# A change to a kernel

A Trainium2 kernel in Tile for eight cores. Each change is traced through the code before it is run; then its result is given, and at the end why.

## The inputs

From the reference program:

~~~python
D_MODEL = 2048
BATCH = 1
SEQ = 512
DEPTH = 1
P_DIM = 256
CONV_CH = 1024
CONV_WIDTH = 31
ATTN_HEADS = 8
ATTN_HEAD_DIM = 64
ATTN_V_DIM = 2 * ATTN_HEAD_DIM
Q_BLOCK = 128
N_BRANCHES = 2
PEER_HEADS = 8
PEER_N_KEYS = 128
PEER_N_EXPERTS = PEER_N_KEYS * PEER_N_KEYS
PEER_KEY_DIM = 256
PEER_HALF = PEER_KEY_DIM // 2
PEER_TOPK = 16
TOKEN_BLOCK = 128
LN_EPS = 1e-5
ALPHA = (2.0 * DEPTH) ** 0.25
BETA = (8.0 * DEPTH) ** -0.25
COL_CONV = 2 * CONV_CH
COL_Q = ATTN_HEADS * 2 * ATTN_HEAD_DIM
COL_K = ATTN_HEADS * 2 * ATTN_HEAD_DIM
COL_V = ATTN_HEADS * ATTN_V_DIM
COL_GATE = N_BRANCHES * D_MODEL
IN_COLS = COL_CONV + COL_Q + COL_K + COL_V + COL_GATE
SPLITS = (COL_CONV, COL_CONV + COL_Q, COL_CONV + COL_Q + COL_K, COL_CONV + COL_Q + COL_K + COL_V)
kernel_name = "hybrid_conv_diffattn_peer_deepnorm"
~~~

## The kernel

This version passes the check below. Parts that the changes do not touch are left out, as marked.

~~~python
import math
import concourse.bass as bass
import concourse.tile as tile
from concourse import mybir
BF = mybir.dt.bfloat16
F16 = mybir.dt.float16
F32 = mybir.dt.float32
U32 = mybir.dt.uint32
ACT = mybir.ActivationFunctionType
ALU = mybir.AluOpType
AXX = mybir.AxisListType.X
GROUPS = [list(range(8))]
ALL = ("core_a", "core_b", "hbm")
ALPHA = 2.0 ** 0.25
LAM_INIT = 0.8 - 0.6 * math.exp(0.0)
EPS = 1e-5
KB = 1024
ND = 3
def input_shard_spec():
    return {
# ... lines 21 to 32 left out
        "ple_w_proj": (None, None, ALL),
        "ple_w_gate": (None, None, ALL),
        "ple_b_gate": (None, ALL),
    }
def kernel(tc, ins, outs):
    with tc.sbuf_pool(name="big", bufs=1) as big, tc.sbuf_pool(name="sm", bufs=1) as sm, \
            tc.psum_pool(name="ps", bufs=1) as psp:
        with tc.manual_schedule(engines={mybir.EngineType.SP, mybir.EngineType.PE}):
# ... lines 41 to 47 stand in the diff
            inc = cc.remote_dma_broadcast_einops(out, in_, remote_sem=cc.sems[0], **pat)
            cc.wait_inc(cc.sems[0], inc, acquire=[out])
    O_UT, O_W, O_A, O_B, O_C, O_E, O_US = 0, 48 * KB, 112 * KB, 128 * KB, 144 * KB, 160 * KB, 176 * KB
    def bt(shape, dt, name, off):
        return big.tile(shape, dt, name=name, offset=off)
    def mm_ps(name="mm", shape=(128, 512), dt=F32):
        return psp.tile(list(shape), dt, name=name, tag="mm", bufs=4)
    def tr_ps(shape, dt, name="tr"):
        return psp.tile(list(shape), dt, name=name, tag="tr", bufs=2)
    def sm_ps(shape, dt, name="smp"):
        return psp.tile(list(shape), dt, name=name, tag="smp", bufs=2)
    def ts(out, in0, s1, op0, s2=None, op1=ALU.bypass):
        return V.tensor_scalar(out=out, in0=in0, scalar1=s1, scalar2=s2, op0=op0, op1=op1)
    idb = sm.tile([128, 128], BF, name="idb")
    G.memset(idb[:], 0.0)
    G.affine_select(out=idb[:], in_=idb[:], compare_op=ALU.not_equal, fill=1.0, base=0, pattern=[[-1, 128]], channel_multiplier=1)
    xn = bt([128, 4, 2048], BF, "xn", O_A)
    def load_x(b):
# ... lines 66 to 71 stand in the diff
    lamv = sm.tile([128, 4, 64], BF, name="lamv")
    def load_small():
        for j, nm in ((0, "conv_dw_b"), (1, "conv_ln_g"), (2, "conv_ln_b"), (3, "attn_subln_g")):
            SY.dma_start(out=vecs[:, j:j + 1], in_=ins[nm][0].rearrange("(p o) -> p o", o=1))
        for j, nm in enumerate(("attn_lambda_q1", "attn_lambda_k1", "attn_lambda_q2", "attn_lambda_k2")):
            SY.dma_start(out=lamv[:, j, :], in_=ins[nm][0:1, :].to_broadcast([128, 64]))
        for br in range(2):
            SY.dma_start(
                out=vecs[:, 8 + 2 * br:10 + 2 * br],
                in_=ins["b_gate"][0, bass.ds(pid * 256 + 2048 * br, 256)].rearrange("(m p) -> p m", p=128),
            )
        for j, nm in ((4, "ln1_g"), (6, "ln1_b"), (12, "ple_b_gate")):
            SY.dma_start(out=vecs[:, j:j + 2], in_=ins[nm][0].rearrange("(m p) -> p m", p=128))
    w_in = ins["w_in"][0].rearrange("(k p) c -> p k c", p=128)
    wsl = {}
    woff = {"q": 16, "k": 20, "v": 24, "a": 28, "g": 32}
    for nm, c0 in (("a", 0), ("g", 1024), ("q", 2048), ("k", 3072), ("v", 4096)):
        t = bt([128, 16, 128], BF, "w" + nm, O_W + woff[nm] * KB)
        SY.dma_start(out=t[:], in_=w_in[:, :, bass.ds(pid * 128 + c0, 128)])
        wsl[nm] = t
        if nm == "a":
            load_x(2)
            load_x(3)
        if nm == "k":
            load_small()
    wgt = []
    for br in range(2):
        t = bt([128, 16, 256], BF, f"wgt{br}", O_W + (36 + 8 * br) * KB)
        SY.dma_start(out=t[:], in_=w_in[:, :, bass.ds(pid * 256 + (5120 + 2048 * br), 256)])
        wgt.append(t)
    def slot(i):
        return i * 4 * KB if i < 12 else O_US + (i - 12) * 4 * KB
# ... lines 104 to 108 left out
        SY.dma_start(out=us[:], in_=ins["peer_u"][0, bass.ds(pid * 2048 + i * 128, 128), :])
        us_tiles.append(us)
    xc = bt([128, 4, 256], BF, "xc", O_C + 4 * KB)
    SY.dma_start(out=xc[:], in_=ins["x"][0, :, bass.ds(pid * 256, 256)].rearrange("(b p) c -> p b c", p=128))
    keys = sm.tile([128, 2, 128], BF, name="keys")
    SY.dma_start(out=keys[:], in_=ins["peer_sub_keys"][0, 0].rearrange("c n d -> n c d"))
# ... lines 115 to 117 left out
    wq = bt([128, 16, 256], BF, "wqp", O_E + 8 * KB)
    load_us(0)
    load_us(1)
    SY.dma_start(out=cwo[:], in_=ins["conv_w_out"][0].rearrange("(k p) c -> p k c", p=128))
    SY.dma_start(out=awo[:], in_=ins["attn_w_o"][0].rearrange("(k p) c -> p k c", p=128))
    load_us(2)
    SY.dma_start(out=wout[:], in_=ins["w_out"][0].rearrange("(k p) c -> p k c", p=128))
    load_us(3)
    SY.dma_start(out=wq[:], in_=ins["peer_w_q"][0].rearrange("(k p) c -> p k c", p=128))
    for i in range(4, 14):
        load_us(i)
    idh = sm.tile([128, 128], F16, name="idh")
# ... lines 130 to 162 left out
    xT = bt([128, 16, 512], BF, "xT", O_W)
    pa = mm_ps("pa")
    pg = mm_ps("pg")
    def xtr(b):
        for hf in range(2):
# ... lines 168 to 171 left out
            dst = xT[:, hf * 8:hf * 8 + 8, b * 128:(b + 1) * 128]
# ... lines 173 to 193 left out
    diag = bt([128, 31, 128], BF, "diag", O_B)
    for w in range(31):
        ts(diag[:, w, :], idb[:], dwf[:, w:w + 1], ALU.mult)
    def proj(w, c0=0):
        p = mm_ps("pj")
        for k in range(16):
            T.matmul(p[:], lhsT=w[:, k, c0:c0 + 128], rhs=xT[:, k, :], start=(k == 0), stop=(k == 15))
        return p
    def rsqrt(out, x, n, name):
        y = sm.tile([128, n], F32, name="rsy" + name)
        t = sm.tile([128, n], F32, name="rst" + name)
        ts(t[:].bitcast(U32), x.bitcast(U32), 1, ALU.logical_shift_right)
        ts(y[:].bitcast(U32), t[:].bitcast(U32), -1.0, ALU.mult, float(0x5F3759DF), ALU.add)
        for it in range(2):
            V.tensor_mul(t[:], y[:], y[:])
            V.scalar_tensor_tensor(out=t[:], in0=t[:], scalar=-0.5, in1=x, op0=ALU.mult, op1=ALU.mult)
            V.scalar_tensor_tensor(out=out if it == 1 else y[:], in0=t[:], scalar=1.5, in1=y[:], op0=ALU.add, op1=ALU.mult)
    vf = sm.tile([128, 24], F32, name="vf")
    ls = sm.tile([128, 4], F32, name="ls")
    lt = bt([128, 2, 64], F32, "lt", O_C + 14 * KB)
    V.tensor_copy(vf[:, 0:12], vecs[:, 0:12])
    ts(vf[:, 12:14], vf[:, 1:3], 0.5, ALU.mult)
    ts(vf[:, 14:18], vf[:, 8:12], 0.5, ALU.mult)
    ts(vf[:, 18:19], vf[:, 3:4], 1.0 - LAM_INIT, ALU.mult)
    V.tensor_mul(lt[:], lamv[:, 0:4:2, :], lamv[:, 1:4:2, :])
    V.tensor_reduce(out=ls[:, 0:2], in_=lt[:], axis=AXX, op=ALU.add)
    S.activation(out=ls[:, 0:2], in_=ls[:, 0:2], func=ACT.Exp)
    V.tensor_sub(ls[:, 2:3], ls[:, 1:2], ls[:, 0:1])
    ts(ls[:, 3:4], ls[:, 2:3], -LAM_INIT, ALU.add)
    tg = bt([128, 512], F32, "tg", O_B + 8 * KB)
    S.activation(out=tg[:], in_=pg[:], func=ACT.Tanh, scale=0.5)
    hp = bt([128, 544], F16, "hp", O_B + 10 * KB)
    V.memset(hp[:, 0:30], 0.0)
    V.scalar_tensor_tensor(out=hp[:, 30:542], in0=tg[:], scalar=1.0, in1=pa[:], op0=ALU.add, op1=ALU.mult)
# ... lines 228 to 245 stand in the diff
            T.matmul(p[:], lhsT=e2f[:, 0, :], rhs=v, start=(i == 0), stop=False)
            T.matmul(p[:], lhsT=e2b[:, 1, :], rhs=q, start=False, stop=(i == len(pairs) - 1))
        st = bt([2, n], F32, "st" + name, off)
        V.tensor_copy(st[:], p[:])
        sg = bt([16, n], F32, "sg" + name, off + n * 4)
        send(sg[:], st[:], repeat="R p f -> S (R p) f")
        return sg
    def stats_tok(sg, nb, n, eps, name):
        p = sm_ps([128, nb, 2], F32, "tk")
        for b in range(nb):
            T.matmul(p[:, b, :], lhsT=sg[:, b * 128:(b + 1) * 128], rhs=sel2[:], start=True, stop=True)
        mv = sm.tile([128, 2, nb], F32, name="mv" + name)
        ts(mv[:].rearrange("p k b -> p b k"), p[:], 1.0 / n, ALU.mult)
        mr = sm.tile([128, 2, nb], F16, name="mr" + name)
        V.tensor_copy(mr[:, 0, :], mv[:, 0, :])
        var = sm.tile([128, nb], F32, name="var" + name)
        V.tensor_mul(var[:], mv[:, 0, :], mv[:, 0, :])
        V.tensor_sub(var[:], mv[:, 1, :], var[:])
        ts(var[:], var[:], 0.0, ALU.max, eps, ALU.add)
        rsqrt(mr[:, 1, :], var[:], nb, name)
        return mr
# ... lines 267 to 276 stand in the diff
    fac = sm.tile([128, 8], F32, name="fac")
    es = {}
    def scores(b):
        L = (b + 1) * 128
        for m in range(2):
            s = mm_ps("sc")
            r0 = 64 * m
            T.matmul(s[:, 0:L], lhsT=qT[r0:r0 + 64, b * 128:(b + 1) * 128], rhs=kT[r0:r0 + 64, 0:L], start=True, stop=False)
            T.matmul(s[:, 0:L], lhsT=ones[:], rhs=alr[:, 0:L], start=False, stop=False)
            T.matmul(s[:, b * 128:L], lhsT=idb[:], rhs=msk[:], start=False, stop=True)
            V.tensor_reduce(out=nmx[:, b, m:m + 1], in_=s[:, 0:L], axis=AXX, op=ALU.max)
            ts(nmx[:, b, m:m + 1], nmx[:, b, m:m + 1], -0.125, ALU.mult)
            e = bt([128, 512], F16, f"e{b}{m}", O_C + 8 * KB + (2 * (b % 2) + m) * KB)
            S.activation(out=e[:, 0:L], in_=s[:, 0:L], func=ACT.Exp, scale=0.125, bias=nmx[:, b, m:m + 1], accum_out=zs[:, b, m:m + 1])
            es[b, m] = e
    aws = {}
    def combine(b):
        L = (b + 1) * 128
# ... lines 295 to 316 stand in the diff
    scores(1)
    vn = bt([128, 4, 128], F16, "vn", O_B + 15 * KB)
    p = tr_ps([128, 4, 128], F16)
# ... lines 320 to 354 stand in the diff
        for hf in range(2):
            p = tr_ps([128, 8, 128], BF)
            for kk in range(8):
                k = hf * 8 + kk
                T.transpose(p[:, kk, :], us_tiles[i][:, k * 128:(k + 1) * 128], idb[:])
            if hf == 0 and not act:
                V.tensor_copy(ut[:, 0:8, :], p[:])
# ... lines 362 to 367 stand in the diff
    for b in range(4):
        S.activation(out=osc[:, b * 128:(b + 1) * 128], in_=po[:, b * 128:(b + 1) * 128], func=ACT.Square, scale=r0t[:, b:b + 1], accum_out=oss[:, b:b + 1])
    ts(oss[:], oss[:], 1.0 / 128.0, ALU.mult, EPS, ALU.add)
    rs = sm.tile([128, 4], F32, name="rso")
    rsqrt(rs[:], oss[:], 4, "o")
# ... lines 373 to 378 stand in the diff
    S.activation(out=th[:], in_=c32[:], func=ACT.Tanh, scale=vf[:, 12:13], bias=vf[:, 13:14])
    ts(c32[:], c32[:], vf[:, 12:13], ALU.mult, vf[:, 13:14], ALU.add)
# ... lines 381 to 394 stand in the diff
        for nm, w, g in (("yc", cwo, gc), ("ya", awo, go)):
            p = mm_ps(nm, (128, 2, 256))
            for m in range(2):
                for k in range(8):
                    T.matmul(p[:, m, :], lhsT=w[:, k, m * 128:(m + 1) * 128], rhs=g[:, k, t0:t0 + 256], start=(k == 0), stop=(k == 7))
            ps.append(p)
        m0 = bt([128, 2, 256], F32, f"m0{h}", O_C + 8 * KB)
        V.scalar_tensor_tensor(out=m0[:], in0=gt[:, 0:2, t0:t0 + 256], scalar=1.0, in1=ps[0][:], op0=ALU.add, op1=ALU.mult)
        m1 = bt([128, 2, 256], F32, f"m1{h}", O_C + 10 * KB)
        V.scalar_tensor_tensor(out=m1[:], in0=gt[:, 2:4, t0:t0 + 256], scalar=1.0, in1=ps[1][:], op0=ALU.add, op1=ALU.mult)
        mx = bt([128, 2, 256], F16, f"mx{h}", O_C + (12 + h) * KB)
        V.tensor_add(mx[:], m0[:], m1[:])
        mg = bt([128, 8, 2, 256], F16, f"mg{h}", O_B + 8 * KB * h)
        send(mg[:].rearrange("p r m t -> p r (m t)"), mx[:].rearrange("p m t -> p (m t)"), repeat="R p f -> S p R f")
        return mg
    def zmm(h, mg, mid=None):
        t0 = 256 * h
        zps = mm_ps("z", (128, 2, 256))
        for m in range(2):
            if m and mid:
                mid()
            for k in range(16):
                T.matmul(zps[:, m, :], lhsT=wout[:, k, m * 128:(m + 1) * 128], rhs=mg[:, k // 2, k % 2, :], start=(k == 0), stop=(k == 15))
        z2 = bt([128, 2, 256], F32, f"z2{h}", O_W + (36 + 2 * h) * KB)
        V.scalar_tensor_tensor(out=z2[:], in0=xcT[:, :, t0:t0 + 256], scalar=2.0 * ALPHA, in1=zps[:], op0=ALU.mult, op1=ALU.add)
        z16 = bt([128, 2, 256], F16, f"z16{h}", O_W + (40 + h) * KB)
        V.tensor_copy(z16[:], z2[:])
# ... lines 422 to 428 stand in the diff
        stats_bc(bc[:, 1, :], mr, 1, 2)
        V.tensor_tensor(out=z2[:], in0=z2[:], in1=bc[:, 0:1, :].to_broadcast([128, 2, 256]), op=ALU.subtract)
# ... lines 431 to 438 stand in the diff
    utr(1)
    z2A, zpA = zmm(0, mgA)
    utr(2)
    sgA = []
    z2B, zpB = zmm(1, mgB, lambda: sgA.append(stats_send(zpA, 256, "z0", O_W + 60 * KB)))
# ... lines 444 to 452 stand in the diff
    utr(7, True)
    Wall = bt([128, 16, 512], F16, "Wall", O_B)
    qpT = bt([128, 2, 512], F16, "qpT", O_A + 8 * KB)
    sc = bt([128, 4, 2, 128], F32, "scr", O_A)
    def qp(h):
# ... lines 458 to 464 stand in the diff
            p = sm_ps([128, 2, 128], F32, "sps")
            for c in range(2):
# ... lines 467 to 522 stand in the diff
    Vt = {}
    def load_v(i):
        Vt[i] = bt([128, 2048], BF, f"v{i}", O_W + vslot[i] * 4 * KB)
        SY.dma_start(out=Vt[i][:], in_=ins["peer_v"][0, i * 128:(i + 1) * 128, :])
    for i in range(16):
        load_v(i)
        if i == 3:
# ... lines 530 to 532 left out
    ixu = sm.tile([128, 4, 2, 16], U32, name="ixu")
    def top16(vals, idx, src, tmp):
        V.max(out=vals[:, 0:8], in_=src)
        V.max_index(out=idx[:, 0:8], in_max=vals[:, 0:8], in_values=src)
        V.match_replace(out=tmp, in_to_replace=vals[:, 0:8], in_values=src, imm_value=-3.0e38)
        V.max(out=vals[:, 8:16], in_=tmp)
        V.max_index(out=idx[:, 8:16], in_max=vals[:, 8:16], in_values=tmp)
    for b in range(4):
        for c in range(2):
            tmp = sm.tile([128, 128], F32, name="tk", tag="tk", bufs=2)
            top16(val[:, b, c, :], ixu[:, b, c, :], sc[:, b, c, :], tmp[:])
    cand = bt([128, 4, 16, 16], F32, "cand", O_A + 4 * KB)
    for b in range(4):
        V.tensor_tensor(
            out=cand[:, b, :, :],
            in0=val[:, b, 0, :].unsqueeze(2).to_broadcast([128, 16, 16]),
            in1=val[:, b, 1, :].unsqueeze(1).to_broadcast([128, 16, 16]),
            op=ALU.add,
# ... lines 551 to 558 left out
    pab = sm.tile([128, 2, 64], U32, name="pab")
    V.tensor_scalar(out=pab[:, 0, :], in0=posu[:].rearrange("p b k -> p (b k)"), scalar1=4, scalar2=None, op0=ALU.logical_shift_right)
    V.tensor_scalar(out=pab[:, 1, :], in0=posu[:].rearrange("p b k -> p (b k)"), scalar1=15, scalar2=None, op0=ALU.bitwise_and)
# ... lines 562 to 564 left out
    for c in range(2):
        mk = bt([128, 64, 16], F16, f"mk{c}", O_A + 10 * KB)
        V.tensor_tensor(
            out=mk[:],
            in0=pabh[:, c, :].unsqueeze(2).to_broadcast([128, 64, 16]),
            in1=io16[:, 0:16].unsqueeze(1).to_broadcast([128, 64, 16]),
            op=ALU.is_equal,
        )
        V.tensor_tensor(
            out=mk[:].rearrange("p (b k) a -> p b k a", b=4),
            in0=mk[:].rearrange("p (b k) a -> p b k a", b=4),
            in1=ixh[:, :, c, :].unsqueeze(2).to_broadcast([128, 4, 16, 16]),
            op=ALU.mult,
        )
        with nc.allow_low_precision(reason="sum of one nonzero index below 128, exact in fp16"):
            V.tensor_reduce(out=Lt[:, :, c, :], in_=mk[:].rearrange("p (b k) a -> p b k a", b=4), axis=AXX, op=ALU.add)
    eb = sm.tile([128, 4, 16], F32, name="eb")
    V.tensor_tensor(out=eb[:], in0=best[:], in1=best[:, :, 0:1].to_broadcast([128, 4, 16]), op=ALU.subtract)
    S.activation(out=eb[:], in_=eb[:], func=ACT.Exp)
    gz = sm.tile([128, 4], F32, name="gz")
    V.tensor_reduce(out=gz[:], in_=eb[:], axis=AXX, op=ALU.add)
    V.reciprocal(gz[:], gz[:])
    V.tensor_tensor(out=Lt[:, :, 2, :], in0=eb[:], in1=gz[:].unsqueeze(2).to_broadcast([128, 4, 16]), op=ALU.mult)
# ... lines 588 to 599 stand in the diff
        pl = sm_ps([16, 2, 3, 128], F16, "pl")
        for bb in range(2):
# ... lines 602 to 610 stand in the diff
    V.tensor_copy(Lf[:], Lr[:])
    Lw = sm.tile([128, 4, 16], F32, name="Lw")
    Grs = [bt([128, 8, 16, 16], F16, f"Gr{q}", O_E + 4 * KB * q) for q in range(4)]
    Gss = [bt([128, 8, 16, 16], F16, f"Gs{q}", O_A + 4 * KB * q if q < 2 else slot(8 + q)) for q in range(4)]
    def gbuild(t4):
        q, r4 = t4 // 4, t4 % 4
        oj = sm.tile([128, 4, 128], F16, name="oj", tag="oj", bufs=2)
        oi = sm.tile([128, 4, 128], F16, name="oi", tag="oi", bufs=2)
        p = sm_ps([128, 4, 128], F32, "gps")
        for u in range(4):
            t = t4 * 4 + u
            wt = Lf[:, 2, t:t + 1] if q < ND else Lw[:, q, t - 16 * q:t - 16 * q + 1]
            V.tensor_scalar(out=oj[:, u, :], in0=io16[:], scalar1=Lf[:, 1, t:t + 1], scalar2=None, op0=ALU.is_equal)
            V.tensor_scalar(out=oi[:, u, :], in0=io16[:], scalar1=Lf[:, 0, t:t + 1], scalar2=wt, op0=ALU.is_equal, op1=ALU.mult)
            T.matmul(p[:, u, :], lhsT=oj[:, u, :], rhs=oi[:, u, :], start=True, stop=True)
        S.copy(Gss[q][:].rearrange("p s i t -> p (s i) t")[:, :, r4 * 4:r4 * 4 + 4], p[:].rearrange("p u i -> p i u"))
        if r4 == 3:
            send(Grs[q][:].rearrange("p r i t -> p r (i t)"), Gss[q][:].rearrange("p s i t -> p s (i t)"), rearrange="R p S f -> S p R f")
    def wmul(q, n=2):
        w = Wall[:, :, q * 128:(q + 1) * 128].rearrange("p i (r t) -> p i r t", r=8)
        g = Grs[q][:].rearrange("p r i t -> p i r t")
        for c in range(n):
            sl = slice(c * 16 // n, (c + 1) * 16 // n)
            if q < ND:
# ... lines 635 to 637 left out
            else:
                S.copy(w[:, sl], g[:, sl])
# ... lines 640 to 643 left out
    def swap16(dst, src, name, mul=None):
        tp = sm.tile([128, 32], F32, name="tp" + name, tag="tp", bufs=2)
        V.transpose(out=tp[:], in_=src[:].rearrange("p r b -> p (r b)"))
        t0 = sm.tile([128, 16], F32, name="sw" + name, tag="sw", bufs=2)
        ts(t0[:], tp[:, 0:16], mk2[:, 0:1], ALU.mult)
        V.scalar_tensor_tensor(out=dst if mul is None else t0[:], in0=tp[:, 16:32], scalar=mk2[:, 1:2], in1=t0[:], op0=ALU.mult, op1=ALU.add)
# ... lines 650 to 655 left out
        V.scalar_tensor_tensor(out=i2[:], in0=li, scalar=128.0, in1=lj, op0=ALU.mult, op1=ALU.add)
# ... lines 657 to 665 left out
    def dot(n):
# ... lines 667 to 670 left out
        if k % 4 == 3:
            V.scalar_tensor_tensor(out=pr, in0=ug[:], scalar=1.0, in1=x1reps[q][:], op0=ALU.mult, op1=ALU.mult, accum_out=acc)
        else:
            V.tensor_tensor(out=pr, in0=ug[:], in1=x1reps[q][:], op=ALU.mult)
            S.activation(out=pr, in_=pr, func=ACT.Identity, accum_out=acc)
    def dots_end(q):
        h2 = sm.tile([128, 2, 16], F32, name=f"h2{q}", tag="i2", bufs=2)
        for c in range(2):
            S.activation(out=h2[:, c, :], in_=hgs[q][:], func=ACT.Gelu_apprx_tanh)
        swap16(Lw[:, q, :], h2, f"h{q}", Lf[:, 2, q * 16:q * 16 + 16])
    gidx(ND)
# ... lines 682 to 685 left out
    def hook(k):
# ... lines 687 to 690 left out
        if n == 57:
            for d in range(8):
                dot(d)
                gather(d + 8)
        if n >= 112 and n % 8 == 0:
            gbuild(n // 8 - 6)
    us_order = [11, 12, 13]
# ... lines 698 to 704 stand in the diff
        dot(d)
# ... lines 706 to 814 stand in the diff
        for m in range(2):
            T.transpose(po2[:, m * 128:(m + 1) * 128], ocs[b][:, m, :], idh[:])
        ob = sm.tile([128, 256], BF, name="ob", tag="ob", bufs=1)
# ... lines 818 to 831 stand in the diff
    gbuild(12)
    gbuild(13)
    ymm(1, 1)
    ln2_sum(0)
    gbuild(14)
    gbuild(15)
    ymm(1, 2)
# ... lines 839 to 856 left out
~~~

## The check

Each version is built for the chip and then run in the instruction-level simulator with its race detector on. The run must end, and the outputs must be finite and agree with the reference within bounds. A version can fail by a data race, a semaphore race, a deadlock, NaN or inf, wrong values, a read of memory that it has not written, or a refusal by the build. The simulator fills memory that was never written with NaN and refuses most reads of bytes that still belong to an earlier tile. Tile gives a tile its slot at its first write; tiles of one tag take their slots in the order in which the code first writes them, while other ready work may be reordered; a deadlock over slots is found when the kernel is built.

## Change 1, to the kernel above

~~~diff
--- before.py
+++ after.py
@@ -41,7 +41,6 @@
             _emit(tc, ins, outs, big, sm, psp)
 def _emit(tc, ins, outs, big, sm, psp):
     nc = tc.nc
-    pid = nc.partition_id()
     V, S, G, T, SY = nc.vector, nc.scalar, nc.gpsimd, nc.tensor, nc.sync
     def send(out, in_, **pat):
         with tc.collective(replica_groups=GROUPS, shared_outs=[out], sems=1) as cc:
@@ -66,6 +65,7 @@
         SY.dma_start(out=xn[:, b, :], in_=ins["x"][0, b * 128:(b + 1) * 128, :])
     load_x(0)
     load_x(1)
+    pid = nc.partition_id()
     dwr = sm.tile([31, 128], BF, name="dwr")
     S.dma_start(out=dwr[:], in_=ins["conv_dw_w"][0, :, 0, :])
     vecs = sm.tile([128, 14], BF, name="vecs")
@@ -228,18 +228,6 @@
     pq = proj(wsl["q"])
     qT = bt([128, 512], F16, "qT", O_B + 12 * KB)
     S.copy(qT[:], pq[:])
-    pc = mm_ps("pc")
-    for w in range(31):
-        T.matmul(pc[:], lhsT=diag[:, w, :], rhs=hp[:, w:w + 512], start=(w == 0), stop=(w == 30))
-    c32 = bt([128, 512], F32, "c32", O_B + 8 * KB)
-    S.activation(out=c32[:], in_=pc[:], func=ACT.Identity, bias=vf[:, 0:1])
-    c16 = bt([128, 512], F16, "c16", O_B + 4 * KB)
-    V.tensor_copy(c16[:], c32[:])
-    csq = bt([128, 512], BF, "csq", O_B + 5 * KB)
-    S.activation(out=csq[:], in_=c32[:], func=ACT.Square)
-    pk = proj(wsl["k"])
-    kT = bt([128, 512], F16, "kT", O_B + 13 * KB)
-    S.copy(kT[:], pk[:])
     def stats_send(pairs, n, name, off):
         p = sm_ps([2, n], F32, "st")
         for i, (v, q) in enumerate(pairs):
@@ -267,10 +255,43 @@
     def stats_bc(dst, mr, kind, nb):
         for b in range(nb):
             T.matmul(dst[:, b * 128:(b + 1) * 128], lhsT=mr[:, kind, b:b + 1].to_broadcast([128, 128]), rhs=idh[:], start=True, stop=True)
-    csg = stats_send([(c16[:], csq[:])], 512, "c", O_W + 60 * KB)
+    pk = proj(wsl["k"])
+    kT = bt([128, 512], F16, "kT", O_B + 13 * KB)
+    S.copy(kT[:], pk[:])
     pv = proj(wsl["v"])
     vT = bt([128, 512], F16, "vT", O_B + 14 * KB)
     S.copy(vT[:], pv[:])
+    fillq = []
+    def fill(n):
+        for _ in range(min(n, len(fillq))):
+            fillq.pop(0)()
+    conv = {}
+    def conv_step(w):
+        if w == 0:
+            conv["p"] = sm_ps([128, 512], F32, "pc")
+        T.matmul(conv["p"][:], lhsT=diag[:, w, :], rhs=hp[:, w:w + 512], start=(w == 0), stop=(w == 30))
+        if w == 30:
+            c32 = bt([128, 512], F32, "c32", O_B + 8 * KB)
+            S.activation(out=c32[:], in_=conv["p"][:], func=ACT.Identity, bias=vf[:, 0:1])
+            c16 = bt([128, 512], F16, "c16", O_B + 4 * KB)
+            V.tensor_copy(c16[:], c32[:])
+            csq = bt([128, 512], BF, "csq", O_B + 5 * KB)
+            S.activation(out=csq[:], in_=c32[:], func=ACT.Square)
+            conv["c"] = (c32, c16, csq)
+    for w in range(31):
+        fillq.append(lambda w=w: conv_step(w))
+    gt = bt([128, 4, 512], F16, "gt", O_C)
+    gps = {}
+    def gate_step(j, k):
+        br, m = j // 2, j % 2
+        if k == 0:
+            gps[j] = mm_ps("pj")
+        T.matmul(gps[j][:], lhsT=wgt[br][:, k, m * 128:(m + 1) * 128], rhs=xT[:, k, :], start=(k == 0), stop=(k == 15))
+        if k == 15:
+            S.activation(out=gt[:, j, :], in_=gps[j][:], func=ACT.Tanh, scale=0.5, bias=vf[:, 14 + j:15 + j])
+    for j in range(4):
+        for k in range(16):
+            fillq.append(lambda j=j, k=k: gate_step(j, k))
     zs = sm.tile([128, 4, 2], F32, name="zs")
     nmx = sm.tile([128, 4, 2], F32, name="nmx")
     oss = sm.tile([128, 4], F32, name="oss")
@@ -295,22 +316,17 @@
         rz = fac[:, 2 * b:2 * b + 1]
         V.reciprocal(rz, zs[:, b, 1:2])
         V.scalar_tensor_tensor(out=rz, in0=rz, scalar=zs[:, b, 0:1], in1=ls[:, 3:4], op0=ALU.mult, op1=ALU.mult)
-        aw = bt([128, 512], F16, f"aw{b}", O_B + 10 * KB)
+        aw = bt([128, 512], F16, f"aw{b}", O_C + (12 + b % 2) * KB)
         V.scalar_tensor_tensor(out=aw[:, 0:L], in0=es[b, 1][:, 0:L], scalar=rz, in1=es[b, 0][:, 0:L], op0=ALU.mult, op1=ALU.add)
         p = tr_ps([128, 4, 128], F16)
         for kb in range(b + 1):
             T.transpose(p[:, kb, :], aw[:, kb * 128:(kb + 1) * 128], idh[:])
-        aT = bt([128, 4, 128], F16, f"aT{b}", O_B + 11 * KB)
+        aT = bt([128, 4, 128], F16, f"aT{b}", O_C + (14 + b % 2) * KB)
         V.tensor_copy(aT[:, 0:b + 1, :], p[:, 0:b + 1, :])
         aws[b] = aT
     def attend(b):
         for kb in range(b + 1):
             T.matmul(po[:, b * 128:(b + 1) * 128], lhsT=aws[b][:, kb, :], rhs=vn[:, kb, :], start=(kb == 0), stop=(kb == b))
-    gt = bt([128, 4, 512], F16, "gt", O_C)
-    def gate(j):
-        br, m = j // 2, j % 2
-        p = proj(wgt[br], m * 128)
-        S.activation(out=gt[:, j, :], in_=p[:], func=ACT.Tanh, scale=0.5, bias=vf[:, 14 + j:15 + j])
     go = bt([128, 8, 512], F16, "go", O_A + 8 * KB)
     gc = bt([128, 8, 512], F16, "gc", O_A)
     scores(0)
@@ -320,35 +336,6 @@
     for b in range(4):
         T.transpose(p[:, b, :], vT[:, b * 128:(b + 1) * 128], idh[:])
     V.tensor_copy(vn[:], p[:])
-    gate(0)
-    cmu = mm_ps("cmu")
-    crs = mm_ps("crs")
-    po = sm_ps([128, 512], F32, "po")
-    combine(0)
-    scores(2)
-    combine(1)
-    attend(0)
-    attend(1)
-    scores(3)
-    gate(1)
-    cmr = stats_tok(csg, 4, 1024.0, EPS, "c")
-    combine(2)
-    xcT = bt([128, 2, 512], BF, "xcT", O_W + 16 * KB)
-    p = tr_ps([128, 2, 512], BF)
-    for m in range(2):
-        for b in range(4):
-            T.transpose(p[:, m, b * 128:(b + 1) * 128], xc[:, b, m * 128:(m + 1) * 128], idb[:])
-    nc.any.tensor_copy(xcT[:], p[:])
-    attend(2)
-    combine(3)
-    keyT = sm.tile([128, 2, 128], BF, name="keyT")
-    p = tr_ps([128, 2, 128], BF)
-    for c in range(2):
-        T.transpose(p[:, c, :], keys[:, c, :], idb[:])
-    nc.any.tensor_copy(keyT[:], p[:])
-    attend(3)
-    stats_bc(cmu, cmr, 0, 4)
-    stats_bc(crs, cmr, 1, 4)
     uts = {}
     def utr(i, act=False):
         ut = bt([128, 16, 128], BF, f"ut{i}", slot(ut_slot[i]))
@@ -362,6 +349,24 @@
             else:
                 S.copy(ut[:, hf * 8:hf * 8 + 8, :], p[:])
         uts[i] = ut
+    fill(10)
+    po = sm_ps([128, 512], F32, "po")
+    combine(0)
+    scores(2)
+    fill(11)
+    combine(1)
+    attend(0)
+    scores(3)
+    fill(10)
+    combine(2)
+    attend(1)
+    fill(6)
+    c32, c16, csq = conv["c"]
+    csg = stats_send([(c16[:], csq[:])], 512, "c", O_W + 60 * KB)
+    combine(3)
+    attend(2)
+    fill(10)
+    attend(3)
     osc = bt([128, 512], F32, "osc", O_B)
     r0t = sm.tile([128, 4], F32, name="r0t")
     V.reciprocal(r0t[:], zs[:, :, 0])
@@ -373,6 +378,25 @@
     V.tensor_mul(rs[:], rs[:], r0t[:])
     on = bt([128, 4, 128], F16, "on", O_B + 2 * KB)
     V.tensor_tensor(out=on[:], in0=po[:].rearrange("p (b v) -> p b v", b=4), in1=rs[:].unsqueeze(2).to_broadcast([128, 4, 128]), op=ALU.mult)
+    fill(8)
+    cmr = stats_tok(csg, 4, 1024.0, EPS, "c")
+    xcT = bt([128, 2, 512], BF, "xcT", O_W + 16 * KB)
+    p = tr_ps([128, 2, 512], BF)
+    for m in range(2):
+        for b in range(4):
+            T.transpose(p[:, m, b * 128:(b + 1) * 128], xc[:, b, m * 128:(m + 1) * 128], idb[:])
+    nc.any.tensor_copy(xcT[:], p[:])
+    fill(6)
+    p = tr_ps([128, 4, 128], F16)
+    for b in range(4):
+        T.transpose(p[:, b, :], on[:, b, :], idh[:])
+    oT = bt([128, 512], F16, "oT", O_B + 3 * KB)
+    ts(oT[:], p[:].rearrange("p b v -> p (b v)"), vf[:, 18:19], ALU.mult)
+    send(go[:], oT[:], repeat="R p f -> S p R f")
+    cmu = mm_ps("cmu")
+    crs = mm_ps("crs")
+    stats_bc(cmu, cmr, 0, 4)
+    stats_bc(crs, cmr, 1, 4)
     V.tensor_sub(c32[:], c32[:], cmu[:])
     V.tensor_mul(c32[:], c32[:], crs[:])
     th = bt([128, 512], F32, "th", O_B + 6 * KB)
@@ -381,14 +405,12 @@
     cn = bt([128, 512], F16, "cn", O_C + 14 * KB)
     V.scalar_tensor_tensor(out=cn[:], in0=th[:], scalar=1.0, in1=c32[:], op0=ALU.add, op1=ALU.mult)
     send(gc[:], cn[:], repeat="R p f -> S p R f")
-    gate(2)
-    p = tr_ps([128, 4, 128], F16)
-    for b in range(4):
-        T.transpose(p[:, b, :], on[:, b, :], idh[:])
-    oT = bt([128, 512], F16, "oT", O_B + 3 * KB)
-    ts(oT[:], p[:].rearrange("p b v -> p (b v)"), vf[:, 18:19], ALU.mult)
-    send(go[:], oT[:], repeat="R p f -> S p R f")
-    gate(3)
+    keyT = sm.tile([128, 2, 128], BF, name="keyT")
+    p = tr_ps([128, 2, 128], BF)
+    for c in range(2):
+        T.transpose(p[:, c, :], keys[:, c, :], idb[:])
+    nc.any.tensor_copy(keyT[:], p[:])
+    fill(64)
     def branches(h):
         t0 = 256 * h
         ps = []
@@ -422,7 +444,7 @@
         zq = bt([128, 2, 256], BF, f"zq{h}", O_W + (42 + h) * KB)
         S.activation(out=zq[:], in_=z2[:], func=ACT.Square)
         return z2, [(z16[:, m, :], zq[:, m, :]) for m in range(2)]
-    x1T = bt([128, 2, 16, 256], F16, "x1T", O_C)
+    x1T = bt([128, 16, 512], F16, "x1T", O_C)
     def norm1(h, z2, mr):
         bc = mm_ps("bc", (128, 2, 256))
         stats_bc(bc[:, 0, :], mr, 0, 2)
@@ -431,8 +453,26 @@
         V.tensor_tensor(out=z2[:], in0=z2[:], in1=bc[:, 1:2, :].to_broadcast([128, 2, 256]), op=ALU.mult)
         x1c = bt([128, 2, 256], F16, f"x1c{h}", O_W + (44 + h) * KB)
         for m in range(2):
-            ts(x1c[:, m, :].rearrange("p (q r t) -> p r q t", q=4, r=4), z2[:, m, :].rearrange("p (r q t) -> p r q t", q=4, r=4), vf[:, 4 + m:5 + m], ALU.mult, vf[:, 6 + m:7 + m], ALU.add)
-        send(x1T[:, h].rearrange("p (r m) t -> p r (m t)", r=8), x1c[:].rearrange("p m t -> p (m t)"), repeat="R p f -> S p R f")
+            ts(x1c[:, m, :], z2[:, m, :], vf[:, 4 + m:5 + m], ALU.mult, vf[:, 6 + m:7 + m], ALU.add)
+        send(x1T[:, :, 256 * h:256 * h + 256].rearrange("p (r m) t -> p r m t", r=8), x1c[:], repeat="R p m t -> S p R m t")
+    pw = bt([128, 2, 256], BF, "pw", O_A + 2 * KB)
+    SY.dma_start(out=pw[:], in_=ins["ple_w_proj"][0].rearrange("(k p) c -> p k c", p=128))
+    pn = bt([128, 4, 256], BF, "pn", O_A)
+    SY.dma_start(out=pn[:], in_=ins["p"][0, 0].rearrange("(b p) c -> p b c", p=128))
+    pnT = bt([128, 2, 4, 128], BF, "pnT", O_A + 3 * KB)
+    eT = bt([128, 2, 512], F16, "eT", O_A + 14 * KB)
+    def ple_t():
+        p = tr_ps([128, 2, 4, 128], BF)
+        for k in range(2):
+            for b in range(4):
+                T.transpose(p[:, k, b, :], pn[:, b, k * 128:(k + 1) * 128], idb[:])
+        S.copy(pnT[:], p[:])
+    def ple_e():
+        for m in range(2):
+            p = sm_ps([128, 512], F32, "e")
+            for k in range(2):
+                T.matmul(p[:], lhsT=pw[:, k, m * 128:(m + 1) * 128], rhs=pnT[:, k].rearrange("p b t -> p (b t)"), start=(k == 0), stop=(k == 1))
+            S.mul(eT[:, m, :], p[:], 0.5)
     utr(0)
     mgA = branches(0)
     mgB = branches(1)
@@ -444,9 +484,11 @@
     mrA = stats_tok(sgA[0], 2, 2048.0, 4.0 * EPS, "z0")
     utr(3, True)
     sgB = stats_send(zpB, 256, "z1", O_W + 62 * KB)
+    ple_t()
     utr(4, True)
     norm1(0, z2A, mrA)
     mrB = stats_tok(sgB, 2, 2048.0, 4.0 * EPS, "z1")
+    ple_e()
     utr(5, True)
     norm1(1, z2B, mrB)
     utr(6, True)
@@ -458,7 +500,7 @@
         p = mm_ps("qp", (128, 2, 256))
         for c in range(2):
             for k in range(16):
-                T.matmul(p[:, c, :], lhsT=wq[:, k, c * 128:(c + 1) * 128], rhs=x1T[:, h, k, :], start=(k == 0), stop=(k == 15))
+                T.matmul(p[:, c, :], lhsT=wq[:, k, c * 128:(c + 1) * 128], rhs=x1T[:, k, 256 * h:256 * h + 256], start=(k == 0), stop=(k == 15))
         S.copy(qpT[:, :, 256 * h:256 * h + 256], p[:])
     def qs(h):
         for b in (2 * h, 2 * h + 1):
@@ -467,56 +509,49 @@
                 T.matmul(p[:, c, :], lhsT=qpT[:, c, b * 128:(b + 1) * 128], rhs=keyT[:, c, :], start=True, stop=True)
             S.copy(sc[:, b, :, :], p[:])
     hps = {}
-    NC = 64 * ND
-    def hmm(i, h=None, hook=None):
+    NC = 128 * ND
+    def hmm(i, c0=0, c1=NC, hook=None):
         if i not in hps:
-            hps[i] = mm_ps("h", (128, 2, NC))
-        p = hps[i]
+            hps[i] = mm_ps("h")
         for k in range(16):
-            if h is None:
-                T.matmul(p[:], lhsT=uts[i][:, k, :], rhs=x1T[:, :, k, 0:NC], start=(k == 0), stop=(k == 15))
-            else:
-                T.matmul(p[:, h, :], lhsT=uts[i][:, k, :], rhs=x1T[:, h, k, 0:NC], start=(k == 0), stop=(k == 15))
+            T.matmul(hps[i][:, c0:c1], lhsT=uts[i][:, k, :], rhs=x1T[:, k, c0:c1], start=(k == 0), stop=(k == 15))
             if hook:
                 hook(k)
     def hact(i):
-        S.activation(
-            out=Wall[:, i, 0:2 * NC].rearrange("p (q h x) -> p h q x", q=ND, h=2),
-            in_=hps[i][:].rearrange("p h (q x) -> p h q x", q=ND),
-            func=ACT.Gelu_apprx_tanh,
-        )
-    x1os = []
-    def own_x1(b):
-        x1s = bt([128, 2, 2, 16, 4], F16, f"x1s{b}", O_A + 14 * KB)
-        src = x1T[:, bass.ds(pid // 4, 1), :, bass.ds((pid % 4) * 16 + b * 64, 16)].rearrange("p h (sh s m) t -> p (h sh) m s t", sh=2, m=2)
-        for sh in range(2):
-            for m in range(2):
-                S.copy(x1s[:, m, sh].rearrange("p t s -> p s t"), src[:, sh, m, :, :])
+        S.activation(out=Wall[:, i, 0:NC], in_=hps[i][:, 0:NC], func=ACT.Gelu_apprx_tanh)
+    x1ss, x1os = {}, {}
+    def own(q):
+        return x1T[:, :, bass.ds(pid * 16 + q * 128, 16)]
+    def own_cp(b):
+        x1ss[b] = bt([128, 2, 4, 16, 2], F16, f"x1s{b}", O_A + 12 * KB + 512 * b)
+        for m in range(2):
+            S.copy(x1ss[b][:, m].rearrange("p n t s -> p n s t"), own(b).rearrange("p (n s m) t -> p m n s t", n=4, s=2)[:, m])
+    def own_tr(b):
         p = tr_ps([128, 2, 128], F16)
         for m in range(2):
-            T.transpose(p[:, m, :], x1s[:, m].rearrange("p sh t s -> p (sh t s)"), idh[:])
-        x1o = sm.tile([128, 256], F16, name="x1o", tag="x1o", bufs=4)
-        S.copy(x1o[:], p[:].rearrange("p m c -> p (m c)"))
-        x1os.append(x1o)
-    x1reps = {}
-    def own_rep(q):
-        xd = bt([128, 16, 8, 16], F16, f"xd{q}", O_E)
-        own = x1T[:, bass.ds(pid // 4, 1), :, bass.ds((pid % 4) * 16 + q * 64, 16)].rearrange("p h k t -> p (h k) t")
-        S.copy(xd[:], own.unsqueeze(2).to_broadcast([128, 16, 8, 16]))
+            T.transpose(p[:, m, :], x1ss[b][:, m].rearrange("p n t s -> p (n t s)"), idh[:])
+        x1os[b] = sm.tile([128, 256], F16, name="x1o", tag="x1o", bufs=4)
+        S.copy(x1os[b][:], p[:].rearrange("p m c -> p (m c)"))
+    xds, x1reps = {}, {}
+    def rep_cp(q):
+        xds[q] = bt([128, 16, 8, 16], F16, f"xd{q}", O_E + 4 * KB * (q - 2))
+        S.copy(xds[q][:], own(q).unsqueeze(2).to_broadcast([128, 16, 8, 16]))
+    def rep_tr(q):
         xr = bt([128, 2048], F16, f"xr{q}", O_E + 4 * KB * q)
         for hf in range(2):
             p = tr_ps([128, 8, 128], F16)
             for kk in range(8):
-                T.transpose(p[:, kk, :], xd[:, hf * 8 + kk].rearrange("p r t -> p (r t)"), idh[:])
+                T.transpose(p[:, kk, :], xds[q][:, hf * 8 + kk].rearrange("p r t -> p (r t)"), idh[:])
             S.copy(xr[:, hf * 1024:hf * 1024 + 1024], p[:].rearrange("p k c -> p (k c)"))
         x1reps[q] = xr
     qp(0)
-    hmm(0, 0)
+    hmm(0, 0, 256)
     qs(0)
     qp(1)
-    hmm(0, 1)
+    hmm(0, 256, NC)
     qs(1)
     hact(0)
+    rep_cp(3)
     hmm(1)
     hact(1)
     vslot = [11] + list(range(11)) + [12, 13, 14, 15]
@@ -588,12 +623,18 @@
     for i, u in ((2, 8), (3, 9), (4, 10), (5, 14)):
         utr(u, True)
         if i == 3:
-            own_rep(3)
+            rep_tr(3)
+        if i == 4:
+            own_tr(0)
+            own_tr(1)
+        if i == 5:
+            own_tr(2)
+            own_tr(3)
         hmm(i)
         hact(i)
-        if i >= 4:
-            own_x1(2 * i - 8)
-            own_x1(2 * i - 7)
+        if i == 3:
+            for b in range(4):
+                own_cp(b)
     utr(15, True)
     Ls = bt([16, 8, 3, 64], F16, "Ls", O_A + 8 * KB)
     for half in range(2):
@@ -602,9 +643,8 @@
             for kd in range(3):
                 T.transpose(pl[:, bb, kd, :], Lt[:, half * 2 + bb, kd, :], idh[:])
         for bb in range(2):
-            for q2 in range(2):
-                t0 = bb * 32 + q2 * 16
-                V.tensor_copy(Ls[:, 4 * half:4 * half + 4, :, t0:t0 + 16], pl[:, bb, :, q2 * 64:q2 * 64 + 64].rearrange("p k (r t) -> p r k t", r=4))
+            t0 = 32 * half + 16 * bb
+            V.tensor_copy(Ls[:, :, :, t0:t0 + 16], pl[:, bb].rearrange("p k (s t) -> p s k t", s=8))
     Lr = sm.tile([128, 3, 64], F16, name="Lr")
     send(Lr[:].rearrange("p k t -> p (k t)"), Ls[:].rearrange("p s k t -> p s (k t)"), rearrange="R p S f -> S (R p) f")
     Lf = sm.tile([128, 3, 64], F32, name="Lf")
@@ -698,7 +738,7 @@
     for i in range(6, 16):
         if us_order:
             utr(us_order.pop(0), True)
-        hmm(i, None, hook)
+        hmm(i, hook=hook)
         hact(i)
     wmul(0, 4)
     for d in range(8, 16):
@@ -706,109 +746,85 @@
     dots_end(3)
     pgw = bt([128, 16, 256], BF, "pgw", O_A)
     SY.dma_start(out=pgw[:], in_=ins["ple_w_gate"][0].rearrange("(k p) c -> p k c", p=128))
-    pw = bt([128, 2, 256], BF, "pw", O_A + 8 * KB)
-    SY.dma_start(out=pw[:], in_=ins["ple_w_proj"][0].rearrange("(k p) c -> p k c", p=128))
-    pn = bt([128, 4, 256], BF, "pn", O_A + 9 * KB)
-    SY.dma_start(out=pn[:], in_=ins["p"][0, 0].rearrange("(b p) c -> p b c", p=128))
-    pnT = bt([128, 2, 4, 128], BF, "pnT", O_A + 11 * KB)
-    lgs = bt([128, 256], BF, "lgs", O_A + 13 * KB)
-    lbs = bt([128, 256], BF, "lbs", O_A + 13 * KB + 512)
+    lgs = bt([128, 256], BF, "lgs", O_A + 11 * KB)
+    lbs = bt([128, 256], BF, "lbs", O_A + 11 * KB + 512)
     for t, nm in ((lgs, "ln2_g"), (lbs, "ln2_b")):
-        for sh in range(2):
+        for n in range(4):
             SY.dma_start(
-                out=t[sh * 64:(sh + 1) * 64, :],
-                in_=ins[nm][0, sh * 1024:(sh + 1) * 1024].rearrange("(o s f) -> o s f", o=1, s=4).to_broadcast([16, 4, 256]),
+                out=t[n * 32:(n + 1) * 32, :],
+                in_=ins[nm][0, n * 512:(n + 1) * 512].rearrange("(o s f) -> o s f", o=1, s=2).to_broadcast([16, 2, 256]),
             )
     pbg = sm.tile([128, 2], F32, name="pbg")
     ts(pbg[:], vecs[:, 12:14], 0.5, ALU.mult)
-    tki = bt([128, 129], U32, "tki", O_A + 14 * KB)
+    tki = bt([128, 129], U32, "tki", O_A + 8 * KB)
     G.iota(tki[:, 0:128], pattern=[[1, 128]], base=0, channel_multiplier=0)
     G.iota(tki[:, 128:129], pattern=[[0, 1]], base=0, channel_multiplier=1)
-    ts(tki[:], tki[:], 2, ALU.logical_shift_right, 15, ALU.bitwise_and)
-    tkf = bt([128, 129], F32, "tkf", O_A + 15 * KB)
+    ts(tki[:], tki[:], 1, ALU.logical_shift_right, 15, ALU.bitwise_and)
+    tkf = bt([128, 129], F32, "tkf", O_A + 9 * KB)
     V.tensor_copy(tkf[:], tki[:])
     b8 = sm.tile([128, 128], F32, name="b8")
-    ts(b8[:], tkf[:, 0:128], tkf[:, 128:129], ALU.is_equal, 1.0 / 8.0, ALU.mult)
-    eT = bt([128, 2, 512], F16, "eT", O_US + 8 * KB)
-    def ple_t():
-        p = tr_ps([128, 2, 4, 128], BF)
-        for k in range(2):
-            for b in range(4):
-                T.transpose(p[:, k, b, :], pn[:, b, k * 128:(k + 1) * 128], idb[:])
-        S.copy(pnT[:], p[:])
-    def ple_e():
-        for m in range(2):
-            p = sm_ps([128, 512], F32, "e")
-            for k in range(2):
-                T.matmul(p[:], lhsT=pw[:, k, m * 128:(m + 1) * 128], rhs=pnT[:, k].rearrange("p b t -> p (b t)"), start=(k == 0), stop=(k == 1))
-            S.mul(eT[:, m, :], p[:], 0.5)
-    ov = outs[0][0].rearrange("(r q t) d -> q r t d", r=8, q=4)
+    ts(b8[:], tkf[:, 0:128], tkf[:, 128:129], ALU.is_equal, 1.0 / 2048.0, ALU.mult)
+    ov = outs[0][0].rearrange("(q t) d -> q t d", q=4)
     Ys, yss = {}, {}
     def ymm(b, n):
         if n == 0:
             Ys[b] = bt([128, 2048], F16, f"Y{b}", O_US + (b % 2) * 4 * KB)
-            yss[b] = bt([128, 256], F16, f"ys{b}", O_A + 14 * KB + 512 * (1 + b % 2))
+            yss[b] = bt([128, 256], F16, f"ys{b}", O_A + 12 * KB + 512 * (b % 2))
         Y, ys = Ys[b], yss[b]
         p = mm_ps("y")
         for i in range(16):
             T.matmul(p[:], lhsT=Wall[:, i, b * 128:(b + 1) * 128], rhs=Vt[i][:, n * 512:(n + 1) * 512], start=(i == 0), stop=(i == 15))
         S.copy(Y[:, n * 512:n * 512 + 512], p[:])
-        if n % 2 == 1:
-            sh = n // 2
-            dst, src = ys[sh * 64:(sh + 1) * 64, :], Y[:, sh * 1024:(sh + 1) * 1024]
-            with tc.collective(replica_groups=GROUPS, shared_outs=[dst], shared_ins=[src], sems=1) as cc:
-                inc = cc.remote_dma_broadcast_einops(dst, src, remote_sem=cc.sems[0], reduce="R (S t) (s f) -> S (t s) f", sizes={"S": 8, "s": 4}, op=ALU.add)
-                cc.wait_inc(cc.sems[0], inc, acquire=[dst], acquire_for_writing=[src])
+        dst, src = ys[n * 32:(n + 1) * 32, :], Y[:, n * 512:(n + 1) * 512]
+        with tc.collective(replica_groups=GROUPS, shared_outs=[dst], shared_ins=[src], sems=1) as cc:
+            inc = cc.remote_dma_broadcast_einops(dst, src, remote_sem=cc.sems[0], reduce="R (S t) (s f) -> S (t s) f", sizes={"S": 8, "s": 2}, op=ALU.add)
+            cc.wait_inc(cc.sems[0], inc, acquire=[dst], acquire_for_writing=[src])
     zfs, bas, x2gs, ocs = {}, {}, {}, {}
     def ln2_sum(b):
-        z = bt([128, 256], F32, f"zf{b}", O_US + 10 * KB)
-        V.scalar_tensor_tensor(out=z[:], in0=x1os[b][:], scalar=ALPHA, in1=yss[b][:], op0=ALU.mult, op1=ALU.add)
-        bs = sm.tile([128, 6], F32, name="bs", tag="bs", bufs=1)
-        V.bn_stats(out=bs[:], in_=z[:])
-        ba = sm.tile([128, 4], F32, name="ba", tag="ba", bufs=1)
-        V.bn_aggr(out=ba[:, 0:2], in_=bs[:])
-        V.tensor_mul(ba[:, 2:3], ba[:, 0:1], ba[:, 0:1])
-        V.tensor_add(ba[:, 1:2], ba[:, 1:2], ba[:, 2:3])
+        z = bt([128, 256], F32, f"zf{b}", slot(3) + (b % 2) * KB)
+        ba = sm.tile([128, 2], F32, name="ba", tag="ba", bufs=2)
+        V.scalar_tensor_tensor(out=z[:], in0=x1os[b][:], scalar=ALPHA, in1=yss[b][:], op0=ALU.mult, op1=ALU.add, accum_out=ba[:, 0:1])
+        zs2 = bt([128, 256], F32, f"zs2{b}", slot(4) + (b % 2) * KB)
+        S.activation(out=zs2[:], in_=z[:], func=ACT.Square, accum_out=ba[:, 1:2])
         p = sm_ps([128, 2], F32, "b8p")
-        T.matmul(p[:], lhsT=b8[:], rhs=ba[:, 0:2], start=True, stop=True)
-        mv = sm.tile([128, 4], F32, name="mv2", tag="mv2", bufs=1)
+        T.matmul(p[:], lhsT=b8[:], rhs=ba[:], start=True, stop=True)
+        mv = sm.tile([128, 4], F32, name="mv2", tag="mv2", bufs=2)
         V.tensor_copy(mv[:, 0:2], p[:])
-        V.tensor_mul(mv[:, 2:3], mv[:, 0:1], mv[:, 0:1])
-        V.tensor_sub(mv[:, 2:3], mv[:, 1:2], mv[:, 2:3])
+        V.scalar_tensor_tensor(out=mv[:, 2:3], in0=mv[:, 0:1], scalar=mv[:, 0:1], in1=mv[:, 1:2], op0=ALU.mult, op1=ALU.subtract, reverse1=True)
         ts(mv[:, 2:3], mv[:, 2:3], 0.0, ALU.max, EPS, ALU.add)
         rsqrt(mv[:, 3:4], mv[:, 2:3], 1, f"t{b}")
-        ts(z[:], z[:], mv[:, 0:1], ALU.subtract, mv[:, 3:4], ALU.mult)
-        V.tensor_mul(z[:], z[:], lgs[:])
-        x2 = sm.tile([128, 256], F16, name="x2", tag="x2", bufs=1)
-        V.tensor_add(x2[:], z[:], lbs[:])
+        zh = bt([128, 256], F16, f"zh{b}", slot(5) + (b % 2) * KB)
+        ts(zh[:], z[:], mv[:, 0:1], ALU.subtract, mv[:, 3:4], ALU.mult)
+        V.tensor_mul(zh[:], zh[:], lgs[:])
+        x2 = bt([128, 256], F16, f"x2{b}", slot(5) + (b % 2) * KB + 512)
+        V.tensor_add(x2[:], zh[:], lbs[:])
         zfs[b] = x2
     def x2_send(b):
         p = tr_ps([128, 2, 128], F16)
         for m in range(2):
             T.transpose(p[:, m, :], zfs[b][:, m * 128:(m + 1) * 128], idh[:])
-        x2l = sm.tile([128, 2, 4, 2, 16], F16, name="x2l", tag="x2l", bufs=1)
-        for m in range(2):
-            V.tensor_copy(x2l[:, :, :, m, :].rearrange("p sh s t -> p sh t s"), p[:, m].rearrange("p (sh t s) -> p sh t s", sh=2, s=4))
+        x2l = bt([128, 4, 2, 2, 16], F16, f"x2l{b}", slot(6) + (b % 2) * KB)
+        for m in range(2):
+            V.tensor_copy(x2l[:, :, :, m, :].rearrange("p n s t -> p n t s"), p[:, m].rearrange("p (n t s) -> p n t s", n=4, s=2))
         x2g = bt([128, 8, 16, 16], F16, f"x2g{b}", O_E + (b % 2) * 4 * KB)
-        send(x2g[:].rearrange("p r k t -> p r (k t)"), x2l[:].rearrange("p sh s m t -> p (sh s m t)"), repeat="R p f -> S p R f")
+        send(x2g[:].rearrange("p r k t -> p r (k t)"), x2l[:].rearrange("p n s m t -> p (n s m t)"), repeat="R p f -> S p R f")
         x2gs[b] = x2g
     def gate2(b):
         x2g = x2gs[b]
-        p = mm_ps("pl2", (128, 2, 128))
-        for m in range(2):
+        oc = bt([128, 2, 128], F16, f"oc{b}", slot(6) + (b % 2) * KB + 512)
+        for m in range(2):
+            p = mm_ps("pl2", (128, 128))
             for k in range(16):
-                T.matmul(p[:, m, :], lhsT=pgw[:, k, m * 128:(m + 1) * 128], rhs=x2g[:, :, k, :], start=(k == 0), stop=(k == 15))
-        tt = bt([128, 2, 128], F32, f"tt{b}", O_US + 11 * KB)
-        oc = sm.tile([128, 2, 128], F16, name="oc", tag="oc", bufs=1)
-        for m in range(2):
-            S.activation(out=tt[:, m, :], in_=p[:, m, :], func=ACT.Tanh, scale=0.5, bias=pbg[:, m:m + 1])
-            V.scalar_tensor_tensor(out=tt[:, m, :].rearrange("p (r t) -> p r t", r=8), in0=tt[:, m, :].rearrange("p (r t) -> p r t", r=8), scalar=1.0, in1=eT[:, m, :].rearrange("p (r q t) -> p q r t", r=8, q=4)[:, b], op0=ALU.add, op1=ALU.mult)
-        V.tensor_tensor(
-            out=oc[:].rearrange("p m (r t) -> p r m t", r=8),
-            in0=tt[:].rearrange("p m (r t) -> p r m t", r=8),
-            in1=x2g[:, :, bass.ds(pid * 2, 2), :],
-            op=ALU.add,
-        )
+                T.matmul(p[:], lhsT=pgw[:, k, m * 128:(m + 1) * 128], rhs=x2g[:, :, k, :], start=(k == 0), stop=(k == 15))
+            tt = bt([128, 128], F32, f"tt{b}{m}", slot(7) + (b % 2) * KB + 512 * m)
+            S.activation(out=tt[:], in_=p[:], func=ACT.Tanh, scale=0.5, bias=pbg[:, m:m + 1])
+            V.scalar_tensor_tensor(out=tt[:], in0=tt[:], scalar=1.0, in1=eT[:, m, b * 128:(b + 1) * 128], op0=ALU.add, op1=ALU.mult)
+            V.tensor_tensor(
+                out=oc[:, m].rearrange("p (r t) -> p r t", r=8),
+                in0=tt[:].rearrange("p (r t) -> p r t", r=8),
+                in1=x2g[:, :, bass.ds(pid * 2 + m, 1), :].rearrange("p r o t -> p (r o) t"),
+                op=ALU.add,
+            )
         ocs[b] = oc
     def out_send(b):
         po2 = sm_ps([128, 256], F16, "po2")
@@ -818,14 +834,11 @@
         S.copy(ob[:], po2[:])
         og = bt([128, 8, 256], BF, f"og{b}", slot((9, 8)[b % 2]))
         send(og[:], ob[:], repeat="R p f -> S p R f")
-        for r in range(8):
-            (SY, S)[r % 2].dma_start(out=ov[b, r], in_=og[r * 16:r * 16 + 16].rearrange("t s f -> t (s f)"))
+        SY.dma_start(out=ov[b], in_=og[:].rearrange("p r f -> p (r f)"))
     ymm(0, 0)
     wmul(1)
     ymm(0, 1)
-    ple_t()
     ymm(0, 2)
-    ple_e()
     wmul(2)
     ymm(0, 3)
     ymm(1, 0)
~~~

### Trace

**Step 1. Inventory by hunk.**
- `pid = nc.partition_id()` moves below `load_x(1)`.
- The conv block leaves the main line; `pk` moves to sit before `pv`.
- `fillq`, `conv_step` (PSUM tag `smp`) and `gate_step` (tag `mm`) appear, 31 + 64 closures.
- `aw` and `aT` move from O_B to O_C + 12..15 KB; `gate` goes.
- The attention order is rewritten with `fill(...)`; `go` is sent before `gc`.
- `x1T` becomes `[128, 16, 512]` in natural token order; `send` in `norm1` has a four-dim pattern.
- `pw`, `pn`, `pnT`, `eT` move to O_A and their loads to before `branches`.
- `hmm`, `hact`, `own_*`, `rep_*`, `Ls` are re-indexed.
- The tail changes: `ymm` sends four reductions, `ln2_sum` uses sums, new slots 3 to 7, one output DMA.

**Step 2. Is `pid` used before its definition?** `load_x(0)` and `load_x(1)` use only `b`, and `send` does not use it. The first printed use is in `load_small` and the weight loop, both later. Closed by the order of those lines.

**Step 3. The fill count.** Is `conv["c"]` set when read? `fill(10)`, `fill(11)`, `fill(10)` pop 31 closures, w = 0..30, and w = 30 sets it. Then `fill(6)` pops gate j=0, k=0..5, and only then comes `c32, c16, csq = conv["c"]`. `fill(10)` ends j=0 (k=15). `fill(8)` gives j=1 k=0..7, `fill(6)` k=8..13, leaving 34; `fill(64)` takes `min(64, 34)`. All four `gt` rows are written before `branches`.

**Step 4. PSUM slots with PE in code order.**
- `smp`, two slots: `pc` first, then `po` at `attend(0)`. The third, `st`, needs `pc` back, which the `c32` activation frees after w = 30. `tk` follows `st`, freed by `V.tensor_copy(st[:], p[:])`. `po` is held until `on`; no third is needed at once.
- `mm`, four slots: j=0's tile is opened after `scores(3)`, whose two tiles are freed by V and S. At the `stats_bc` calls the open ones are j=1, `cmu`, `crs`; j=2 is the fourth, and j=3 waits until one of j=1, `cmu`, `crs` is freed, whose last matmuls all precede it on PE.

No wait points forward.

**Step 5. Do interleaved groups clear each other's bits?** The Trainium skill's PSUM page says a first matmul clears the bits of its whole bank over the quadrants written. `pc`, the gate tiles and `sc` are separate one-bank tiles. In `po`, `attend(b)` finishes its own kb loop before the next start. `hmm(0, 0, 256)` finishes before `hmm(0, 256, NC)` starts in the same bank; cleared bits keep the data, and nothing adds to the first half again. Harmless.

**Step 6. O_B and O_C bytes.** `diag` is 31·128·2 = 7936 bytes at O_B, live until w = 30. `c16` (O_B+4) and `csq` (+5) are first written after that matmul in code; `osc` at O_B and `th` at +6 come later. `hp` spans 10 to 11.06 KB and is now live during `combine`; the old `aw` at O_B+10 would have collided, hence its move. In O_C: `gt` 0..4, `xc` 4..6, `e` 8..12, `aw` 12 and 13, `aT` 14 and 15. `aT2` follows `attend(0)`; `aT3` in `combine(3)` follows `attend(1)`. `e2m` follows `combine(0)`, `e3m` follows `combine(1)`. `lt` (14..14.5) was read long before, and `cn` at +14 follows `attend(2)`. Whether left-out setup lines hold a tile in O_C+12..16 cannot be seen.

**Step 7. `pw` and `pn` over `gc`.** `pw` (O_A+2 KB) and `pn` (O_A) lie inside `gc` (8 KB at O_A), and their DMAs stand before `branches`, which reads `gc`. Can this lock? `gc` has its first write in code earlier, at `send(gc[:], ...)`, so the loads wait for its release, that is for the matmuls of both `branches`. Those need `cwo`, `awo`, `gc`, `go` and four `mm` tiles, none of which comes from a later SP load. Even if the `mg` sends queue behind `pw`, `branches(1)` does not read `mgA`; `zmm(0, mgA)` comes after both. `ple_t` waits for `pn` on PE after that. The cycle would exist only if `pw` took the bytes between `xn` and `gc`, against code order; the printed order of first writes speaks against it.

**Step 8. The rest of O_A.** `pnT` 3..5 KB and `pw` are last read in `ple_e`, before `sc` (0..4) in `qs(0)`. `eT` holds 14..16 to the end. `mk` 10..12, `x1s` 12..14 (512 bytes each), `Ls` 8..11, `pgw` 0..8, `tki` 8, `tkf` 9, `lgs` and `lbs` 11..12, `yss` 12..13. No printed live pair overlaps; left-out lines are not judged.

**Step 9. Token order.** `Ls` columns t0 = 32·half + 16·bb = 16·(block); `pl[:, bb]` split as `(s t)` sends token s·16+t to core s. Middle case half=1, bb=0: columns 32..47, block 2. Thus own column 16q+t is token 128q+16·pid+t, exactly what `own(q)` slices. `Wall` columns 128q+16r+t match `Grs[q]` as `(r t)`. With NC = 384, `hact` fills 0..383, and `wmul(3)` copies `Grs[3]` into 384..511.

**Step 10. The replicated tile.** `xd3` sits at O_E+4 KB, 4 KB, and `xr3` at O_E+12 KB over `wq`, whose last read is `qp(1)`. `rep_cp(3)` comes before `rep_tr(3)`, and `Grs[1]` is first written later.

**Step 11. LN2 layout.** k = 4n+2s+m, so `own_tr` puts channels 512n+256s+f at partition 32n+2t+s. The reduction `(S t) (s f) -> S (t s) f` into `ys[n*32:...]` gives the same; last trip n=3 covers 96..127. `lgs` fills 32n with `[16, 2, 256]`, agreeing. The `b8` index `(p >> 1) & 15` is t, eight partitions per token, and 8·256 = 2048 matches `1.0 / 2048.0` on sums from both `accum_out` columns. `reverse1=True` should yield E[z²] − mean²; its definition is not printed.

**Step 12. Tail buffers and output.** In slots 3 to 7: `zf` and `zs2` 1 KB each; `zh`, `x2`, `x2l`, `oc`, `tt` 512 bytes at distinct halves by b%2. `x2l` order (n s m t) is natural k for `pgw`; `eT[:, m, b*128:...]` is natural tokens. The merge `p r o t -> p (r o) t` has o = 1, so r steps alone; legality depends on the builder's treatment of a size-one dim. `ov[b]` is 128 tokens by 2048, and `og` as `(r f)` is channel 256r+f. All shapes agree.

**Step 13. New operands.** VectorE's `zh` and `x2` are in SBUF; the two pointer scalars from `mv` are both fp32; the new ScalarE writes to F16 go to SBUF. `own_cp` needs three free dims. All within the rules.

**Step 14. Weighing.** No certain fault was found. The riskiest new access is the `pw`/`pn` load over `gc` ahead of its readers; `send(gc[:], cn[:], ...)` standing earlier, with `branches` independent of the loads, closes it. Should it fail, a slot deadlock at build is likeliest, then a refused operand such as the size-one merge. The forecast is a pass.

Verdict before the run: it passes the check (chance of passing: 66 in 100).

### Result

The version passed the check.

## Why change 1 passed

A near version deadlocked:

~~~text
concourse.bass_interp.DeadlockException: Deadlock detected!
Tile aw0_616 (needed by I-617, InstTensorScalarPtr from kernel.py::320) is waiting for a slot of tag 'offset=141312 bytes=1024 bufs=1 align_bytes=32' of pool 'big' (bufs=1); live tiles on the bytes of that tag's free slots: hp_496.
If tiles on the same bytes must be live at the same time, give one of them other bytes, for example with offset= or a larger ring window.
Core 0, ins I-619, InstMatmult from kernel.py::323 deadlocked waiting for instruction I-617, InstTensorScalarPtr from kernel.py::320 to complete in instruction I-619
[cut]
~~~

From that version to this one:

~~~diff
--- before.py
+++ after.py
@@ -317,10 +317,10 @@
         V.reciprocal(rz, zs[:, b, 1:2])
         V.scalar_tensor_tensor(out=rz, in0=rz, scalar=zs[:, b, 0:1], in1=ls[:, 3:4], op0=ALU.mult, op1=ALU.mult)
-        aw = bt([128, 512], F16, f"aw{b}", O_B + 10 * KB)
+        aw = bt([128, 512], F16, f"aw{b}", O_C + (12 + b % 2) * KB)
         V.scalar_tensor_tensor(out=aw[:, 0:L], in0=es[b, 1][:, 0:L], scalar=rz, in1=es[b, 0][:, 0:L], op0=ALU.mult, op1=ALU.add)
         p = tr_ps([128, 4, 128], F16)
         for kb in range(b + 1):
             T.transpose(p[:, kb, :], aw[:, kb * 128:(kb + 1) * 128], idh[:])
-        aT = bt([128, 4, 128], F16, f"aT{b}", O_B + 11 * KB)
+        aT = bt([128, 4, 128], F16, f"aT{b}", O_C + (14 + b % 2) * KB)
         V.tensor_copy(aT[:, 0:b + 1, :], p[:, 0:b + 1, :])
         aws[b] = aT
~~~

The change lengthens the life of `hp`. Its last reader is now the w = 30 matmul in `conv_step`, run by the third early `fill`, after `combine(0)` and `combine(1)`. PE is listed in `tc.manual_schedule`, so it keeps code order.

Anything in `combine(0)` that needs the bytes of `hp` therefore closes a cycle. `hp` is 544 · 2 = 1088 bytes at `O_B + 10 * KB`. The near version left `aw` there: the message's offset 141312 is 138 · 1024, that is 128 KB + 10 KB. It names `hp_496` as the live tile, I-617 (the write of `aw0`) as waiting for a slot, and the matmul I-619 as waiting for I-617. By `fill(10)` only w = 0..9 were issued; w = 10..30 stand behind the transposes on PE. `aT` at `O_B + 11 * KB` also met the last 64 bytes of `hp`.

The lines `O_C + (12 + b % 2) * KB` and `O_C + (14 + b % 2) * KB` remove both waits. In the earlier passing kernel all 31 conv matmuls stood before `combine(0)`, which protected the old offsets. The deciding rule, that a tile waits for the bytes of a live one, comes from the message.

On a chip. No chip run of this version is shown, and a pass in the simulator leaves that open.

The trace in hindsight. The forecast was right. Step 6 holds the point on which the near version broke: it gave `hp` as 10 to 11.06 KB, "now live during `combine`", and tied the move of `aw` to that. It said the old `aw` "would have collided"; the near run shows the form, a slot deadlock. One line of step 1 is wrong, without effect on the forecast: `pw`, `pn` and `pnT` already lay in O_A, at +8, +9 and +11 KB, and only `eT` comes there from `O_US`. 

Step 6 left open tiles in `O_C` that left-out lines might hold, step 11 the meaning of `reverse1=True`, and step 12 the size-one merge; the pass settles all three for the checker. It also settles step 7's question whether `pw` and `pn` over `gc` lock. Step 14 ranked that load as riskiest, while the near run shows the bytes of `hp` to be the place that did break.

To carry over. When matmuls on an engine kept in code order are deferred past other work, list the tiles they still read, and check that no tile needed by the work now ahead of them takes those bytes.
